# A change to a kernel

A Trainium2 kernel in Tile. Each change is traced through the code before it is run; then its result is given, and at the end why.

## The inputs

From the reference program:

~~~python
D_MODEL = 1024
BATCH = 1
SEQ = 512
DEPTH = 1
CHUNK = 64
GM_GROUPS = 8
GM_GROUP_DIM = D_MODEL // GM_GROUPS
GM_WIDTH = GM_GROUPS * GM_GROUP_DIM
GM_BLOCK = 128
DN_HEADS = 8
DN_DK = 128
DN_DV = 128
DN_KEY = DN_HEADS * DN_DK
DN_VAL = DN_HEADS * DN_DV
DN_CONV = 4
MOE_GROUPS = 4
MOE_EXPERTS_PER_GROUP = 8
N_EXPERTS = MOE_GROUPS * MOE_EXPERTS_PER_GROUP
MOE_TOPK = 2
D_EXPERT = D_MODEL // 2
MOE_BLOCK = 128
LN_EPS = 1e-5
RMS_EPS = 1e-6
L2_EPS = 1e-6
DEEPNORM_ALPHA = (2 * DEPTH) ** 0.25
DEEPNORM_BETA = (8 * DEPTH) ** -0.25
IN_SIZES = (2 * GM_WIDTH, 2 * DN_KEY + DN_VAL, DN_VAL, DN_HEADS, DN_HEADS, D_MODEL, D_MODEL)
IN_WIDTH = 2 * GM_WIDTH + 2 * DN_KEY + 2 * DN_VAL + 2 * DN_HEADS + 2 * D_MODEL
N_META = 16
GRID_W = 64
HEAD_DIM = 128
N_Q_HEADS = 8
N_KV_HEADS = 2
Q_GROUP = N_Q_HEADS // N_KV_HEADS
Q_WIDTH = N_Q_HEADS * HEAD_DIM
KV_WIDTH = N_KV_HEADS * HEAD_DIM
RNN_WIDTH = D_MODEL
RNN_BLOCKS = 8
RNN_BLOCK = RNN_WIDTH // RNN_BLOCKS
CONV_W = 4
def setup_inputs(seed=0):
    out = dict(first_inputs(seed))
    for name, value in second_inputs(seed + 1).items():
        if name != "x":
            out[name + "_2"] = value
    return out
def setup_inputs(seed=0):
    import zlib
    import numpy as np
    out = dict(_drawn_inputs(seed))
    spreads = {}
    factors = {'b_in': 8.0,
     'gm_ln_g': 8.0,
     'gm_ln_b': 22.889,
     'gm_b_s': 7.467,
     'dn_norm_w': 8.0,
     'b_rg': 8.0,
     'b_re': 8.0,
     'rg_ba_2': 38.795,
     'rg_bx_2': 8.0,
     'q_norm_g_2': 8.0,
     'k_norm_g_2': 8.0}
    for name, (base, spread) in spreads.items():
        noise = np.random.default_rng([zlib.crc32(name.encode()), seed]).standard_normal(out[name].shape)
        drawn = base * np.exp(spread * noise) if base else spread * noise
        out[name] = __import__('jax').numpy.asarray(drawn.astype(out[name].dtype))
    for name, factor in factors.items():
        out[name] = (out[name] * factor).astype(out[name].dtype)
    return out
~~~

## The kernel

This version passes the check below. Parts that the changes do not touch are left out, as marked.

~~~python
import math
from contextlib import ExitStack
import numpy as np
import concourse.bass as bass
import concourse.tile as tile
from concourse import mybir
from concourse._compat import with_exitstack
FT = mybir.dt.float32
FR = mybir.dt.float32r
I32 = mybir.dt.int32
BF = mybir.dt.bfloat16
AF = mybir.ActivationFunctionType
# ... lines 13 to 16 left out
S = 512
D = 1024
NT = 4
NK = 8
NH = 8
ALPHA = 2.0 ** 0.25
LN_EPS = 1e-5
EPS = 1e-6
FREE = (AF.Copy, AF.Identity, AF.Square)
MAGIC = float(0x5F3759DF)
TOKS = [slice(t * 128, (t + 1) * 128) for t in range(NT)]
# ... lines 28 to 30 left out
META = 16
# ... lines 32 to 37 left out
def weave(chain, others):
    for f in others:
        next(chain, None)
# ... lines 41 to 45 left out
def by_turns(x):
    return x.rearrange("p (s c) -> p c s", s=2)
def unturned(x):
    return x.rearrange("p (c s) -> p s c", s=2)
def split_views(hi, lo, raw):
    st = [z.rearrange("p k (s c) -> p k s c", s=2) for z in (hi, lo)]
    return st, raw.rearrange("p k (c s) -> p k s c", s=2), [z.rearrange("p k (s c) -> p k c s", s=2) for z in (hi, lo)]
class Net:
    def __init__(self, tc, I, out, dbg=None):
        self.tc, self.nc, self.I, self.out = tc, tc.nc, I, out
# ... lines 56 to 58 left out
    def pool(self, ctx, name, bufs=1, **kw):
        return ctx.enter_context(self.tc.tile_pool(name=name, bufs=bufs, **kw))
    def act(self, out, in_, func, **kw):
        ins = self.nc.scalar.activation(out, in_, func, **kw)
        if func not in FREE:
            if self.last_act is not None:
                self.tc.add_manual_dep(ins.ins, self.last_act.name,
                                       mybir.DependencyInfo(mybir.DependencyClass.NoSync, mybir.DependencyReason.DATA),
                                       reason="order of activation tables")
            self.last_act = ins.ins
        return ins
# ... lines 70 to 72 left out
    def rsqrt_steps(self, y, x, n):
# ... lines 74 to 78 left out
        yield
        for _ in range(3):
            if n == 1:
                nc.vector.scalar_tensor_tensor(a, y, xh, y, op0=OP.mult, op1=OP.mult)
            else:
                nc.vector.tensor_tensor(a, y, y, OP.mult)
                yield
                nc.vector.tensor_tensor(a, a, xh, OP.mult)
            yield
            nc.vector.scalar_tensor_tensor(y, a, 1.5, y, op0=OP.add, op1=OP.mult)
            yield
    def root(self, y, ss, scale, eps):
        self.act(y, ss, AF.Sqrt, scale=scale, bias=self.eps[eps])
    def inv_steps(self, y, ss, scale, eps, n, root=True):
# ... lines 93 to 98 left out
        yield
        nc.vector.reciprocal(y, y)
        yield
        if n == 1:
            nc.vector.scalar_tensor_tensor(a, y, xh, y, op0=OP.mult, op1=OP.mult)
        else:
            nc.vector.tensor_tensor(a, y, y, OP.mult)
            yield
            nc.vector.tensor_tensor(a, a, xh, OP.mult)
        yield
        nc.vector.scalar_tensor_tensor(y, a, 1.5, y, op0=OP.add, op1=OP.mult)
        yield
    def ln_stats(self, xs, eps, mv, rstd):
        nc, sm = self.nc, self.small
        n = len(xs)
        for i, x in enumerate(xs):
            st = sm.tile([128, 2, 6], FT, name="bn_st")
            for j in range(2):
                nc.vector.bn_stats(st[:, j, :], x[:, j * 512:(j + 1) * 512])
            nc.vector.bn_aggr(mv[:, i, :], st.rearrange("p a b -> p (a b)"))
# ... lines 119 to 121 left out
    def split(self, hi, lo, x):
        self.act(hi, x, AF.Copy)
        self.nc.vector.tensor_tensor(lo, x, hi.bitcast(FT), OP.subtract)
# ... lines 125 to 129 left out
    def wchunk(self, wap, r0, nk, c0, ncol):
        raw = self.wraw_load(wap, r0, nk, c0, ncol)
        hi = self.whl.tile([128, nk, ncol], FR, name="whi")
        lo = self.whl.tile([128, nk, ncol], FR, name="wlo")
        if ncol == 512:
            st, raw, hl = split_views(hi, lo, raw)
            self.split(*st, raw)
            return hl
        self.split(hi, lo, raw)
# ... lines 139 to 141 left out
        raw = self.wraw.tile([128, nk, ncol], FT, name="raw")
        self.nc.sync.dma_start(raw, dram(wap, r0 * W + c0, [[W, 128], [128 * W, nk], [1, ncol]]))
        return raw
    def mm3(self, out, whi, wlo, xhi, xlo, first, last):
        nc = self.nc
        nc.tensor.matmul(out, whi, xhi, start=first, stop=False)
        nc.tensor.matmul(out, whi, xlo, start=False, stop=False)
        nc.tensor.matmul(out, wlo, xhi, start=False, stop=last)
    def dense_fm(self, wap, c0, xT):
        xhi, xlo = xT
        hi, lo = self.wchunk(wap, 0, NK, c0, 128)
        ps = self.psA.tile([128, 512], FT, name="psA")
        for k in range(NK):
            self.mm3(ps, hi[:, k, :], lo[:, k, :], by_turns(xhi[:, k, :]), by_turns(xlo[:, k, :]), k == 0, k == NK - 1)
# ... lines 156 to 164 left out
    def dense_tok(self, ws, xT, toks):
        for tok in toks:
            M = tok.stop - tok.start
            ps = self.psA.tile([128, 512], FT, name="psA")
            n = 2 * len(ws)
            for k in range(n):
                hi, lo = ws[k // 2]
                xhi, xlo = self.rows_of(xT, k, tok)
                self.mm3(ps[:M], xhi, xlo, hi[:, k % 2, :], lo[:, k % 2, :], k == 0, k == n - 1)
            yield ps
    def bcast(self, pool, ap, n, name, offset=0):
# ... lines 176 to 182 left out
        raw = self.small.tile([rows, 128], FT, name="rows")
# ... lines 184 to 187 left out
        ps = self.psB.tile([128, 512], FT, name="psB")
# ... lines 189 to 210 left out
    def block1(self, octx, mctx):
        nc, tc, I = self.nc, self.tc, self.I
        hctx = ExitStack()
        hp = self.pool(hctx, "hp", side="right")
        hT = hp.tile([128, NK, S], FR, name="hT_hi"), hp.tile([128, NK, S], FR, name="hT_lo")
# ... lines 216 to 240 left out
    def small_columns(self, c1):
        I = self.I
        b_in = I["b_in"]
        self.vec = self.columns(c1, [(b_in, 0, 48), (b_in, 6160, 16), (I["dn_norm_w"], 0, 1)], "vec")
        self.cw = self.columns(c1, [(I["dn_conv_w"], 0, 96)], "cw")
    def layer_in(self, ctx, gp, v, hT):
        nc, I = self.nc, self.I
# ... lines 248 to 254 left out
        raw = lambda k: self.wraw_load(w_in, k * 256, 2, 1024, 512)
# ... lines 256 to 266 left out
        st = vp.tile([128, 2, 6], FT, name="xst")
        mv = vp.tile([128, 2], FT, name="xmv")
        neg, mean, ve, rs = (vp.tile([128, NT], FT, name=f"x_{n}") for n in ("neg", "mean", "ve", "rs"))
        lo, ws = {}, []
        def split_w(n):
            st, r, hl = split_views(*(self.whl.tile([128, 2, 512], FR, name=m) for m in ("whi", "wlo")), raws[n])
            ws.append(hl)
            self.act(st[0], r, AF.Copy)
            return lambda: V.tensor_tensor(st[1], r, st[0].bitcast(FT), OP.subtract)
        def stats(t):
            one = slice(t, t + 1)
# ... lines 278 to 280 left out
        def norm(t):
            one = slice(t, t + 1)
# ... lines 283 to 297 left out
        def mm(t):
            ps = self.psA.tile([128, 512], FT, name="psA")
            w = [[z[:, j, :] for z in hl] for hl in ws for j in range(2)]
            xs = [self.rows_of(hT, k, TOKS[t]) for k in range(NK)]
            n = NK if t else 2
            for k0 in range(0, NK, n):
                for i in range(2):
                    for k in range(k0, k0 + n):
                        nc.tensor.matmul(ps, xs[k][i], w[k][0], start=(i == k == 0), stop=False)
            def rest():
                for k in range(NK):
                    nc.tensor.matmul(ps, xs[k][0], w[k][1], start=False, stop=(k == NK - 1))
                return lambda: V.tensor_tensor(v[:, t, :512], ps, self.bv[:, :512], OP.add)
            return rest
        with self.tc.manual_schedule(engines={E.PE, E.DVE, E.Activation}):
            self.act(self.small.tile([128, 1], FT, name="warm"), self.eps[EPS], AF.Sqrt)
            for j in range(2):
                V.bn_stats(st[:, j, :], x[0][:, j * 512:(j + 1) * 512])
            V.bn_aggr(mv, st.rearrange("p a b -> p (a b)"))
# ... lines 317 to 351 left out
    def gmlp_v(self, v, half, ws, hT, t):
        nc = self.nc
        cs = slice(half * 512, (half + 1) * 512)
        for ps in self.dense_tok(ws, hT, TOKS[t:t + 1]):
            nc.vector.tensor_tensor(v[:, t, cs], ps, self.bv[:, cs], OP.add)
            self.act(v[:, t, cs], v[:, t, cs], AF.Gelu)
# ... lines 358 to 363 left out
    def ln_apply(self, x, mean, rstd, g, b):
        nc = self.nc
        nc.vector.scalar_tensor_tensor(x, x, mean, g, op0=OP.subtract, op1=OP.mult)
        for i in range(2):
            c = slice(i * 512, (i + 1) * 512)
            nc.vector.scalar_tensor_tensor(x[:, c], x[:, c], rstd, b[:, c], op0=OP.mult, op1=OP.add)
    def columns_of(self, x, hi, lo, tok):
        nc = self.nc
        M = x.shape[0]
        for k0 in (0, 4):
# ... lines 374 to 376 left out
            ks = slice(k0, k0 + 4)
            self.split(hi[:, ks, tok], lo[:, ks, tok], ps[:, :, :M])
    def gmlp(self, ctx, gp, v, hT):
        nc, I = self.nc, self.I
# ... lines 381 to 386 left out
        ws = gp.tile([128, NK, 128], FT, name="gm_ws")
        nc.sync.dma_start(ws, I["gm_w_s"][0].rearrange("g t s -> t g s"))
        for g0 in range(0, NK, 4):
            ps = self.psB.tile([128, 512], FT, name="psB")
            for g in range(4):
                nc.tensor.transpose(ps[:, g * 128:(g + 1) * 128], ws[:, g0 + g, :], self.ident)
            nc.vector.tensor_copy(wT[:, g0:g0 + 4, :], ps.rearrange("p (g t) -> p g t", g=4))
        nc.vector.memset(wT[64:128, :, 0:64], 0.0)
        ws = [self.wchunk(w_in, k * 128, 2, 1536, 512) for k in range(0, NK, 2)]
        for t in range(NT):
            self.gmlp_v(v, 1, ws, hT, t)
        for t in range(NT):
            self.layer_norm(v[:, t, :], lg, lb)
        yhi = gp.tile([128, NK, S], FR, name="ya_hi")
        ylo = gp.tile([128, NK, S], FR, name="ya_lo")
        for g in range(NK):
            pu = self.dense_fm(w_in, g * 128, hT)
            u = tp.tile([128, S], FT, name="gm_u")
            self.act(halves(u), pu, AF.Gelu, bias=self.vec[:, g:g + 1])
# ... lines 406 to 415 left out
            self.split(yhi[:, g, :], ylo[:, g, :], sf)
# ... lines 417 to 421 left out
    def delta(self, dp, hT, vb):
        nc, I = self.nc, self.I
# ... lines 424 to 426 left out
        kd, at = ([t[n // 2][:, n % 2] for n in range(NT)] for t in (kd2, at2))
# ... lines 428 to 434 left out
        with ExitStack() as c:
# ... lines 436 to 439 left out
            for k in range(NK):
                self.mm3(ps[:16, :], hi[:, k, :], lo[:, k, :], hT[0][:, k, :], hT[1][:, k, :],
# ... lines 442 to 454 left out
            self.act(C["beta"], ab[:, :, 8:16], AF.Sigmoid)
# ... lines 456 to 491 left out
            for m in range(24):
                pq = self.dense_fm(w_in, 2048 + m * 128, hT)
                xc = tp.tile([128, 3 + S], FT, name="xc")
                nc.vector.memset(xc[:, 0:3], 0.0)
                self.act(halves(xc[:, 3:]), pq, AF.Identity, bias=self.vec[:, 16 + m:17 + m])
                yc = tp.tile([128, S], FT, name="yc")
                nc.vector.tensor_scalar(yc, xc[:, 3:], self.cw[:, 72 + m:73 + m], None, op0=OP.mult)
                for j in range(3):
                    nc.vector.scalar_tensor_tensor(yc, xc[:, j:j + S], self.cw[:, 24 * j + m:24 * j + m + 1], yc,
                                                   op0=OP.mult, op1=OP.add)
                if m < 16:
                    s, h = (1 if m < 8 else 0), m % 8
                    dst = qk[:, h, s, :]
                    self.act(dst, yc, AF.Silu)
                    sq = tp.tile([128, S], FT, name="sq")
                    self.act(sq, dst, AF.Square)
# ... lines 508 to 537 left out
            for n in range(NT):
                tok = slice(n * 128, (n + 1) * 128)
# ... lines 540 to 591 left out
        with ExitStack() as c:
# ... lines 593 to 603 left out
            st = t1.tile([128, NH, 128], FT, name="Sst")
            r_ = t1.tile([128, NH, 128], FT, name="rr")
            vn = t1.tile([128, NH, 128], FT, name="vn")
            def inverse(n):
# ... lines 608 to 610 left out
                for b in range(4):
                    bs = slice(32 * b, 32 * b + 32)
# ... lines 613 to 620 left out
                for h0 in range(0, NH, 4):
                    hs = slice(h0, h0 + 4)
# ... lines 623 to 644 left out
            def chunk(n, Y):
                tok = slice(n * 128, (n + 1) * 128)
                for h0 in range(0, NH, 4):
                    hs = slice(h0, h0 + 4)
                    if n == 0:
                        rhs = vb[:, 0, :, :]
                    else:
                        ps = self.psB.tile([128, 4, 128], FT, name="psB")
                        for j in range(4):
                            nc.tensor.matmul(ps[:, j, :], qk[:, h0 + j, 0, tok], st[:, h0 + j, :], start=True, stop=True)
# ... lines 655 to 664 left out
                    for j in range(4):
                        h = h0 + j
                        if n:
                            nc.tensor.matmul(po[:, j, :], qk[:, h, 1, tok], st[:, h, :], start=True, stop=False)
                        nc.tensor.matmul(po[:, j, :], at[n][:, h, :], vn[:, h, :], start=(n == 0), stop=True)
                    if n < NT - 1:
# ... lines 671 to 673 left out
                        if n == 0:
                            nc.vector.tensor_copy(st[:, hs, :], ps)
                        else:
                            for j in range(4):
                                h = h0 + j
                                nc.vector.scalar_tensor_tensor(st[:, h, :], st[:, h, :], C["cd"][:, n, h:h + 1],
# ... lines 680 to 692 left out
            def turned(n, yhi, ylo):
                z = tp.tile([128, NH, 128], FT, name="mz")
                nc.sync.dma_start(z, self.zt_d.rearrange("h p s -> p h s")[:, :, n * 128:(n + 1) * 128])
                for h0 in range(0, NH, 4):
                    hs = slice(h0, h0 + 4)
# ... lines 698 to 700 left out
                    nc.vector.scalar_tensor_tensor(z[:, hs, :], ps, self.vec[:, 64:65], z[:, hs, :],
                                                   op0=OP.mult, op1=OP.mult)
                    self.split(yhi[:, n % 2, hs, :], ylo[:, n % 2, hs, :], z[:, hs, :])
            def gate(dst, c0, b0, func):
                for m in range(NK):
                    z = tp.tile([128, S], FT, name="zs")
                    self.act(halves(z), self.dense_fm(w_in, c0 + m * 128, hT), func, bias=self.vec[:, b0 + m:b0 + m + 1])
                    nc.scalar.dma_start(dst[m], z)
            gate(self.zt_d, 5120, 40, AF.Silu)
            yb = []
            for n in range(NT):
                chunk(n, inverse(n))
                if n % 2:
                    y = [dp.tile([128, 2, NH, 128], FR, name=f"{m}{n // 2}") for m in ("at", "kd")]
# ... lines 715 to 717 left out
            gate(self.gb_d, 7184, 56, AF.Sigmoid)
            gate(self.ga_d, 6160, 48, AF.Sigmoid)
        return yb
    def merge_b(self, tp, yb, mhi, mlo):
        nc, I = self.nc, self.I
        for m in range(NK):
# ... lines 724 to 730 left out
            for i, (yhi, ylo) in enumerate(yb):
                for k in range(NK):
                    self.mm3(pb[:, i * 256:(i + 1) * 256], hi[:, k, :], lo[:, k, :],
# ... lines 734 to 739 left out
            self.split(mhi[:, m, :], mlo[:, m, :], pa)
            if m < MW:
                self.ahead(1)
    def merge(self, ctx, mctx, mhi, mlo):
        nc, I = self.nc, self.I
# ... lines 745 to 751 left out
        self.whl = self.pool(ctx, "whl", 4, side="right")
# ... lines 753 to 763 left out
        ps = self.psB.tile([128, 512], FT, name="psB")
# ... lines 765 to 773 left out
        ws = [self.wchunk(I["w_o"][0], k * 128, 2, 512, 512) for k in range(0, NK, 2)]
        self.ahead(MW2 - 2)
        E = mybir.EngineType
        st = vp.tile([128, NT, 2, 6], FT, name="l1st")
        mv = vp.tile([128, NT, 2], FT, name="l1mv")
        rs = self.nrs[:, 0, :]
        halves = [slice(j * 512, (j + 1) * 512) for j in range(2)]
        y = {}
        def bn(t, j):
            V.bn_stats(st[:, t, j, :], res[:, t, halves[j]])
        def head(t, ps):
# ... lines 785 to 787 left out
            V.bn_aggr(m, st[:, t].rearrange("p a b -> p (a b)"))
# ... lines 789 to 819 left out
        with self.tc.manual_schedule(engines={E.PE, E.DVE, E.Activation}):
# ... lines 821 to 823 left out
            for t, ps in enumerate(self.dense_tok(ws, (mhi, mlo), TOKS)):
# ... lines 825 to 852 left out
    def first_of(self, p, val, best, io, shape):
# ... lines 854 to 860 left out
        oh = p.tile(shape, FT, name="ro_oh", bufs=4)
# ... lines 862 to 884 left out
        ps = self.psB.tile([128, 512], FT, name="psB")
# ... lines 886 to 975 left out
        be = big[1][:, 512:1024].rearrange("p (b e) -> p b e", e=32)[:, :NOV]
# ... lines 977 to 996 left out
    def chunk(self, i):
        if not self.order:
            up, down = (lambda p, ws=ws: [(w, r, 2 * p + j) for w in ws for r in range(2) for j in range(2)]
                        for ws in (("w1", "w3"), ("w2",)))
# ... lines 1001 to 1048 left out
    def moe(self, pctx):
        nc, tc, I = self.nc, self.tc, self.I
        w1, w3, w2 = I["w1"][0], I["w3"][0], I["w2"][0]
        self.psums(pctx, 4, 4)
        with ExitStack() as ctx:
# ... lines 1054 to 1085 left out
            def back(tp, tok):
                M = tok.shape[0]
                PT = tp.tile([128, S], FR, name="PT")
                nc.vector.tensor_scalar(PT[:M], iot[:M], tok, None, op0=OP.is_equal)
                return PT
            def up(tp, XT, es, load):
                M = CAP * len(es)
                h = []
                for w in (0, 1):
                    ps = self.psB.tile([128, 512], FT, name="psB")
                    for r0 in range(0, NK, 4):
                        ws = [load(w, e, r0) for e in es]
                        for k in range(4):
                            for i in range(len(es)):
                                w_ = ws[i][k] if isinstance(ws[i], list) else ws[i][:, k, :]
# ... lines 1101 to 1104 left out
                sl = tp.tile([128, 512], FT, name="sl", bufs=1)
# ... lines 1106 to 1110 left out
            def turn(tp, sl, hT=None):
# ... lines 1112 to 1115 left out
                if hT is None:
                    hT = tp.tile([128, 4, 128], FT, name="hbT", bufs=1)[:, :, :M]
                self.act(hT, ps[:, :4 * M].rearrange("p (k m) -> p k m", k=4), AF.Copy)
                return hT
            def down(tp, hT, es, tok, load):
# ... lines 1121 to 1123 left out
                for r0 in range(0, 4, 2):
                    ws = [load(2, e, r0) for e in es]
                    for k in range(2):
                        for half in range(2):
                            for i in range(len(es)):
                                nc.tensor.matmul(pys[half][CAP * i:CAP * (i + 1), :],
                                                 hT[:, r0 + k, CAP * i:CAP * (i + 1)],
                                                 ws[i][:, k, half * 512:(half + 1) * 512],
# ... lines 1132 to 1136 left out
            def outs(tp, PT, M):
                return *(tp.tile([128, D], FR, name=n, bufs=1) for n in ("yhi", "ylo")), PT, M
            def out(part, ps, gs, half):
                yhi, ylo, _, M = part
                cs = slice(half * 512, (half + 1) * 512)
                self.act(yhi[:M, cs], ps[:M], AF.Copy, scale=gs[:M])
                nc.vector.scalar_tensor_tensor(ylo[:M, cs], ps[:M], gs[:M], yhi[:M, cs].bitcast(FT),
                                               op0=OP.mult, op1=OP.subtract)
            def add(part, t, half):
                yhi, ylo, PT, M = part
                ps = self.psA.tile([128, 512], FT, name="psA")
                cs = slice(half * 512, (half + 1) * 512)
                a = PT[:M, TOKS[t]]
                nc.tensor.matmul(ps, a, by_turns(yhi[:M, cs]), start=True, stop=False)
                nc.tensor.matmul(ps, a, by_turns(ylo[:M, cs]), start=False, stop=True)
# ... lines 1152 to 1161 left out
            def last(tp, hT, tok):
                V, E = nc.vector, mybir.EngineType
                PT, gs = tok
                with tc.manual_schedule(engines={E.PE, E.DVE, E.Activation}):
                    st = self.small.tile([128, 2, 6], FT, name="bn_st")
# ... lines 1167 to 1169 left out
                    def bn(j):
                        V.bn_stats(st[:, j, :], self.res[:, 0, j * 512:(j + 1) * 512])
                    def mm(ps, ws, ks):
                        for k in ks:
                            for i in range(2):
                                c = slice(CAP * i, CAP * (i + 1))
                                nc.tensor.matmul(ps[c, :], hT[:, k, c], ws[i][:, k, :], start=(k == 0), stop=(k == 3))
# ... lines 1177 to 1179 left out
                    ws = [self.next_chunk() for _ in range(2)]
                    mm(pys[1], ws, (0, 1))
                    add(part, 0, 0)()
                    bn(0)
                    mm(pys[1], ws, (2, 3))
# ... lines 1185 to 1189 left out
                    V.bn_aggr(mv, st.rearrange("p a b -> p (a b)"))
# ... lines 1191 to 1232 left out
            self.ahead_into(ODD[0], [tp.tile([128, S], FR, name="PT").bitcast(FT) for _ in range(2)] + [
                tp.tile([128, 512], FT, name="sl", bufs=1),
                tp.tile([128, 4, 128], FT, name="hbT", bufs=1).rearrange("p k m -> p (k m)")])
            self.ahead(MW3)
            self.ahead_into(ODD[1], [tp.tile([128, D], FR, name=n, bufs=1).bitcast(FT) for n in ("yhi", "ylo")])
# ... lines 1238 to 1289 left out
        nc, I = self.nc, self.I
# ... lines 1291 to 1297 left out
        ps = self.psB.tile([128, 512], FT, name="psB")[:, :NK * META].rearrange("p (k m) -> p k m", k=NK)
# ... lines 1299 to 1303 left out
    def meta_kv(self, tp, raws, meanwhile):
        nc = self.nc
        ps = self.psA.tile([128, 512], FT, name="psA")
# ... lines 1307 to 1311 left out
        part = tp.tile([128, 512], FT, name="kvpart", bufs=1)
        nc.vector.tensor_copy(part, ps)
        meanwhile()
        ps = self.psA.tile([128, 512], FT, name="psA")
        nc.tensor.matmul(ps[:META], self.msel, part, start=True, stop=True)
        return ps
    def block2(self, rctx, pctx):
        nc, I = self.nc, self.I
        T = META + S
        h = self.res
        octx = ExitStack()
        self.wraw = self.pool(octx, "wraw", 4, side="right")
        bp = self.pool(octx, "b2c", side="right")
        self.h2_d = self.dr.tile([NT, 128, D], FT, name="h2_d")
        self.q_d = self.dr.tile([NH, 128, S], FT, name="q_d")
        with ExitStack() as ctx:
            gp = self.pool(ctx, "kv", side="right")
            kv = self.kv_tiles(gp)
            xctx = ctx.enter_context(ExitStack())
            xp = self.pool(xctx, "xn", side="right")
            xT = (xp.tile([128, NK, T], FR, name="xn_hi"), xp.tile([128, NK, T], FR, name="xn_lo"))
            with ExitStack() as c:
                vec, cl = self.vec2, self.cl
                self.norm_kvq(c, h, xT, kv, gp)
            rctx.close()
            ga, rn = ([gp.tile([128, S], FT, name=f"{m}{n}") for n in range(NK)] for m in ("ga", "rn"))
            self.whl = self.pool(xctx, "whl", 2, side="right")
            pctx.close()
            pctx = ExitStack()
            self.psums(pctx, 2, 2, 2)
            w_out = I["w_out_2"][0]
            mix = []
            with ExitStack() as c:
                rp = self.pool(c, "rnl", 2)
                tp = self.pool(c, "atl", 2)
                c.enter_context(self.tc.manual_schedule(engines={mybir.EngineType.PE}))
                x = self.rnn_x(rp, 0, vec, xT)
                a0 = st0 = old = None
                for n in range(NK):
                    a = self.attention(tp, n, kv, rn, ga, gp, mix)
                    g = self.gates(rp, n, xT, rn, ga)
                    if n + 1 < NK:
# ... lines 1354 to 1365 stand in the diff
                            r0 = self.rnn(rp, n - 1, cl, st0, rn)
                            next(r0)
                        next(a)
                        if n + 1 < NK:
                            x = self.rnn_x(rp, n + 1, vec, xT)
                        next(g)
                        if n + 1 < NK:
                            next(a)
                        if n:
                            next(r0)
# ... lines 1376 to 1382 stand in the diff
                        next(g)
                        next(a)
                        if n:
                            r0 = self.rnn(rp, n - 1, cl, st0, rn)
                            next(r0)
                        next(a)
                        next(g)
                        next(g)
                        if n + 1 < NK:
                            x = self.rnn_x(rp, n + 1, vec, xT)
                        if n + 1 < NK:
                            next(a)
                        if n:
                            next(r0)
                        if n:
                            next(a0)
                    a0, st0 = a, st
                for _ in self.rnn(rp, n, cl, st, rn):
                    pass
                pd = None
                pss = []
                for k in range(0, NK, 2):
                    if k == 2:
                        next(a0)
                        next(a0)
                    hi, lo = self.wchunk(w_out, k * 128, 2, 0, 512)
                    if k == 0:
                        next(a0)
                        for _ in range(2):
                            pd = self.psD.tile([128, 2, 512], FT, name="psD")
                            pss += [pd[:, 0, :], pd[:, 1, :]]
                    for t in range(NT):
                        self.tm_step(pss[t], hi, lo, mix, k, TOKS[t], NK)
            xctx.close()
# ... lines 1417 to 1430 left out
    def tm_step(self, ps, hi, lo, xT, k0, tok, n):
        for j in range(hi.shape[1]):
            k = k0 + j
            xhi, xlo = self.rows_of(xT, k, tok)
            self.mm3(ps, xhi, xlo, hi[:, j, :], lo[:, j, :], k == 0, k == n - 1)
# ... lines 1436 to 1446 left out
    def kv_tiles(self, p):
        T = META + S
        return dict(khi=p.tile([128, 2, T], FR, name="kThi"), klo=p.tile([128, 2, T], FR, name="kTlo"),
                    vhi=p.tile([128, NT + 1, 256], FR, name="v_hi"), vlo=p.tile([128, NT + 1, 256], FR, name="v_lo"),
                    qs=p.tile([128, NT, NH], FT, name="qs"))
    def norm_kvq(self, c, h, xT, kv, gp):
        nc, I = self.nc, self.I
# ... lines 1454 to 1456 left out
        self.whl = self.pool(c, "whl", 4)
# ... lines 1458 to 1461 left out
        toks = [slice(0, META)] + [slice(META + t * 128, META + (t + 1) * 128) for t in range(NT)]
# ... lines 1463 to 1470 left out
        rt = p1.tile([128, 2, NT, 128], FT, name="rp")
# ... lines 1472 to 1476 left out
        xn, pk, ws, wq = {}, {}, [], []
        def split_kv(n):
            st, r, hl = split_views(*(self.whl.tile([128, 2, 512], FR, name=m) for m in ("whi", "wlo")), raws[n])
            ws.append(hl)
            self.act(st[0], r, AF.Copy)
            return lambda: V.tensor_tensor(st[1], r, st[0].bitcast(FT), OP.subtract)
        def stats(t):
            one = slice(t, t + 1)
# ... lines 1485 to 1489 left out
        def chain(*cols):
            cs = [self.inv_steps(rs[:, i, t:t + 1], ve[:, i, t:t + 1], 1.0 / D, EPS if i else LN_EPS, 1,
                                 False)
                  for i, t in cols]
            for _ in zip(*cs):
                yield
        def apply(t):
            x, r = h[:, t, :], rs[:, 0, t:t + 1]
            def last():
                V.scalar_tensor_tensor(x[:, 512:], x[:, 512:], r, lb[:, 512:], op0=OP.mult, op1=OP.add)
                self.dbg("h2_%d" % t, x)
                xn[t] = p1.tile([128, D], FT, name="xn_tok", bufs=2)
# ... lines 1502 to 1509 left out
        def cols(i, x):
            out = []
            M = x.shape[0]
            for k0 in (0, 4):
# ... lines 1514 to 1516 left out
                k8 = slice(k0, k0 + 4)
# ... lines 1518 to 1521 left out
        def mm(i, ws, split=False):
# ... lines 1523 to 1527 left out
            for hi, lo in ws:
                for j in range(hi.shape[1]):
                    xhi, xlo = self.rows_of(xT, k, toks[i])
                    if split:
# ... lines 1532 to 1534 left out
                    else:
                        self.mm3(ps[:M], xhi, xlo, hi[:, j, :], lo[:, j, :], k == 0, k == NK - 1)
# ... lines 1537 to 1541 left out
            return (ps, rest) if split else ps
        def go(i, ws):
            return [lambda: pk.update({i: mm(i, ws)})]
# ... lines 1545 to 1559 left out
        def split_q(n):
            raw = self.wraw_load(w_in, 2 * n * 128, 2, 0, 512)
            out = []
            for j in range(2):
                st, r, hl = split_views(*(gp.tile([128, 1, 512], FR, name=f"{m}{2 * n + j}") for m in ("ga", "rn")),
                                        raw[:, j:j + 1, :])
                self.act(st[0], r, AF.Copy)
                out.append(lambda st=st, r=r: V.tensor_tensor(st[1], r, st[0].bitcast(FT), OP.subtract))
                wq.append(hl)
            return out
        with self.tc.manual_schedule(engines={E.PE, E.DVE, E.Activation}):
            first, late = self.late
            wl = [split_kv(n) for n in range(2)]
            next(first)
            x, r = h[:, 0, :], rs[:, 0, 0:1]
            xn[0] = p1.tile([128, D], FT, name="xn_tok", bufs=2)
            sq = p.tile([128, 2], FT, name="nsq")
            halves = [slice(0, 512), slice(512, D)]
            for hc in halves:
                V.scalar_tensor_tensor(x[:, hc], x[:, hc], mean[:, 0:1], lg[:, hc], op0=OP.subtract, op1=OP.mult)
                next(first)
# ... lines 1581 to 1600 left out
            pk[1], rest = mm(1, ws, True)
# ... lines 1602 to 1621 left out
            go(2, ws)[0]()
# ... lines 1623 to 1641 left out
            go(3, ws)[0]()
# ... lines 1643 to 1647 left out
            self.split(xT[0][:, :, :META], xT[1][:, :, :META], self.xmeta[:, :, :META])
            go(4, ws)[0]()
# ... lines 1650 to 1654 left out
        with self.tc.manual_schedule(engines={E.PE}):
            for f in put_kv(3):
                f()
            def keys(hd):
# ... lines 1659 to 1665 left out
                self.split(khi[:, hd, META:], klo[:, hd, META:], ps.rearrange("p t c -> p (t c)"))
                self.split(khi[:, hd, :META], klo[:, hd, :META], ps2[:, :META])
# ... lines 1668 to 1678 left out
            ws = [self.wchunk(w_in, k * 128, 2, 512, 512) for k in range(0, NK, 2)]
            for t in range(NT):
                ps = mm(t + 1, ws)
# ... lines 1682 to 1688 left out
    def rope_gain_steps(self, p, t, g, name):
        nc = self.nc
        rp = p.tile([128, 2, NT, 128], FT, name="rp" + name)
        g4 = g.rearrange("p (a s f) -> p s a f", a=2, s=2)
        t5, r5 = (z[:, 1].rearrange("p t (a s f) -> p s t a f", a=2, s=2) for z in (t, rp))
        self.rope_tabs[name] = rp[:, 0], rp[:, 1]
        return [lambda: nc.vector.tensor_tensor(rp[:, 0], t[:, 0], g[:, None, :].to_broadcast([128, NT, 128]), OP.mult)
# ... lines 1696 to 1711 left out
        V.scalar_tensor_tensor(out, out, 1.0, z, op0=OP.add, op1=OP.mult)
        V.tensor_scalar(out, out, 2.0, None, op0=OP.mult)
    def rope_steps(self, tp, x, nh, c, s, out):
        nc = self.nc
        x3 = x.rearrange("p (h d) -> p h d", h=nh)
        o3 = out.rearrange("p (h d) -> p h d", h=nh)
        b = tp.tile([128, nh * 128], FT, name="rope_b%d" % nh)
        x5 = x.rearrange("p (h a s f) -> p s h a f", h=nh, a=2, s=2)
        b5 = b.rearrange("p (h a s f) -> p s h a f", h=nh, a=2, s=2)
        s5 = s.rearrange("p (a s f) -> p s a f", a=2, s=2)
        return [lambda i=i: nc.vector.tensor_tensor(b5[:, i], x5[:, 1 - i],
                                                    s5[:, i, None].to_broadcast([128, nh, 2, 32]), OP.mult)
                for i in range(2)
                ] + [lambda: nc.vector.tensor_tensor(o3, x3, c[:, None, :].to_broadcast([128, nh, 128]), OP.mult),
                     lambda: nc.vector.tensor_tensor(out, out, b, OP.add)]
    def rope(self, *args):
        for f in self.rope_steps(*args):
            f()
    def rnn_start(self, p, vec):
        nc = self.nc
        x = vec[:, 72:88]
        cl = p.tile([128, 2, 16], FT, name="cl")
        y = p.tile([128, 16], FT, name="cl_y")
        c = cl[:, 0, :]
        nc.vector.scalar_tensor_tensor(y, x, -1.0, x, op0=OP.mult, op1=OP.min)
        self.act(y, y, AF.Exp)
        self.log1p_unit(p, c, y, 16)
        nc.vector.tensor_scalar(y, x, 0.0, None, op0=OP.min)
        nc.vector.tensor_tensor(c, y, c, OP.subtract)
        nc.vector.tensor_scalar(c, c, 8.0, None, op0=OP.mult)
        nc.vector.tensor_scalar(cl[:, 1, :], c, -1.0, None, op0=OP.mult)
        return cl
    def rnn_x(self, p, n, vec, xT):
        nc, I = self.nc, self.I
# ... lines 1746 to 1756 stand in the diff
            js = slice(j * H, (j + 1) * H)
            ps = self.psA.tile([128, 512], FT, name="psA")
            for k in range(NK):
                self.mm3(ps[:, :H], hi[:, k, :], lo[:, k, :], by_turns(nhi[:, k, js]), by_turns(nlo[:, k, js]),
                         k == 0, k == NK - 1)
            self.act(halves(xr[:, 2 + j * H:2 + (j + 1) * H]), unturned(ps[:, :H]), AF.Copy)
        c = p.tile([128, T], FT, name="xc")
        nc.vector.tensor_scalar(c, xr[:, 0:T], vec[:, n:n + 1], vec[:, 32 + n:33 + n], op0=OP.mult, op1=OP.add)
# ... lines 1765 to 1789 stand in the diff
        real = (xT[0][:, :, META:], xT[1][:, :, META:])
        ps = self.dense_fm(w_in, 3584 + n * 128, real)
        yield
        self.act(halves(ga[n]), ps, AF.Tanh, scale=0.5)
        yield
        g = rn[n]
        self.act(halves(g), self.dense_fm(w_in, 4608 + n * 128, real), AF.Tanh, scale=0.5)
        yield
        ps = self.dense_fm(w_in, 2560 + n * 128, real)
        x = p.tile([128, S], FT, name="grx")
        self.act(halves(x), ps, AF.Copy)
        y = p.tile([128, S], FT, name="gry")
        self.act(halves(y), ps, AF.Square)
        yield
        nc.vector.tensor_scalar(y, y, 0.044715, 1.0, op0=OP.mult, op1=OP.add)
        nc.vector.tensor_tensor(y, y, x, OP.mult)
        self.act(y, y, AF.Tanh, scale=math.sqrt(2.0 / math.pi))
        nc.vector.scalar_tensor_tensor(y, y, 1.0, x, op0=OP.add, op1=OP.mult)
        nc.vector.scalar_tensor_tensor(g, g, 1.0, y, op0=OP.add, op1=OP.mult)
        yield
    def rnn(self, p, n, cl, st, rn):
        nc = self.nc
        T = META + S
        rg, ig = st
        u = p.tile([128, 2, T], FT, name="th", bufs=1)
        for d in range(2):
            q = 8 * d + n
            r, t = rg[:, d, :], u[:, d, :]
            self.act(t, r, AF.Tanh, scale=cl[:, 1, q:q + 1])
            self.act(r, r, AF.Exp, scale=cl[:, 0, q:q + 1])
            a2 = p.tile([128, T], FT, name="a2", bufs=1)
            self.act(a2, r, AF.Square)
            nc.vector.scalar_tensor_tensor(t, a2, 1.0, t, op0=OP.add, op1=OP.mult)
        yield
        for d in range(2):
            self.act(u[:, d, :], u[:, d, :], AF.Sqrt, scale=0.0625)
        for d in range(2):
            t, g, r = u[:, d, :], ig[:, d, :], rg[:, d, :]
# ... lines 1828 to 1834 left out
        yield
    def attention(self, tp, h, kv, rn, ga, gp, mix):
        nc = self.nc
        H = (META + S) // 2
        khi, klo, vhi, vlo, qs = (kv[n] for n in ("khi", "klo", "vhi", "vlo", "qs"))
        g = h // 4
        qf = tp.tile([128, S], FT, name="qf")
        nc.sync.dma_start(qf, self.q_d[h])
        q = [tp.tile([128, S], FR, name="q" + n) for n in ("hi", "lo")]
        self.split(*q, qf)
        Phi = tp.tile([128, NT + 1, S], FR, name="PThi", bufs=1)
        Plo = tp.tile([128, NT + 1, S], FR, name="PTlo", bufs=1)
        def weights(t):
            tok = TOKS[t]
            ps = self.psD.tile([128, 2, 512], FT, name="psD")
            for j in range(2):
                js = slice(j * H, (j + 1) * H)
                self.mm3(ps[:, j, :H], q[0][:, tok], q[1][:, tok], by_turns(khi[:, g, js]), by_turns(klo[:, g, js]), True, True)
            m = tp.tile([128, 1], FT, name="m", bufs=4)
            nc.vector.tensor_reduce(m, ps[:, :, :H], AX.XY, OP.max)
            nc.vector.scalar_tensor_tensor(m, m, -1.0, qs[:, t, h:h + 1], op0=OP.mult, op1=OP.mult)
            pr = tp.tile([128, 2, H], FT, name="pr", bufs=3)
            s = tp.tile([128, 1], FT, name="s", bufs=4)
            self.act(pr.rearrange("p a (s c) -> p a s c", s=2), ps[:, :, :H].rearrange("p a (c s) -> p a s c", s=2), AF.Exp, bias=m,
# ... lines 1859 to 1863 left out
        def turned(w):
            for t, ps, pf in w:
                pm = ps[:META, 0, H:H + 128]
                nc.tensor.transpose(pm, pf[:, 0:META], self.ident)
                self.split(Phi[:META, 0, TOKS[t]], Plo[:META, 0, TOKS[t]], pm)
            for t, ps, pf in w:
# ... lines 1870 to 1872 left out
                self.split(Phi[:, 1:, TOKS[t]], Plo[:, 1:, TOKS[t]], pt)
        for t in (0, 2):
            w = [weights(t), weights(t + 1)]
            yield
            turned(w)
            if t == 0:
                yield
        yield
        po = self.psB.tile([128, 512], FT, name="psB")
        vs = slice(g * 128, (g + 1) * 128)
        for b in range(NT + 1):
            M = 128 if b else META
            self.mm3(po, vhi[:M, b, vs], vlo[:M, b, vs], by_turns(Phi[:M, b, :]), by_turns(Plo[:M, b, :]), b == 0, b == NT)
        o = tp.tile([128, S], FT, name="ao")
        nc.vector.scalar_tensor_tensor(halves(o), halves(ga[h]), 1.0, unturned(po), op0=OP.add, op1=OP.mult)
        yield
        nc.vector.tensor_tensor(o, o, rn[h], OP.add)
        self.dbg("mix%d" % h, o)
        mix.append([gp.tile([128, S], FR, name=f"{m}{h}") for m in ("ga", "rn")])
        self.split(*mix[h], o)
        yield
    def mix_out(self, octx, ctx, mix, h):
        nc, I = self.nc, self.I
# ... lines 1896 to 1899 left out
        hT = (p.tile([128, NK, S], FR, name="hn_hi"), p.tile([128, NK, S], FR, name="hn_lo"))
        ss, rs = (p.tile([128, NT], FT, name=f"mo_{m}") for m in "sr")
        whl = self.pool(octx, "whlf", 2)
        self.whl = self.pool(ctx, "whl", 4, side="right")
# ... lines 1904 to 1906 left out
        ws = [self.wchunk(I["w_out_2"][0], k * 128, 2, 512, 512) for k in range(0, NK, 2)]
        self.whl = whl
        wf = [self.wchunk(I["w_ffn_in_2"][0], 0, NK, m * 128, 128) for m in (0, NF)]
        xs, lo = {}, []
        def cols(t):
            out = []
            for k0 in (0, 4):
                ps = self.psB.tile([128, 4, 128], FT, name="psB")
                for k in range(4):
                    nc.tensor.transpose(ps[:, k, :], xs[t][:, (k0 + k) * 128:(k0 + k + 1) * 128], self.ident)
# ... lines 1917 to 1920 left out
        with self.tc.manual_schedule(engines={E.PE, E.DVE, E.Activation}):
            for t, ps in enumerate(self.dense_tok(ws, mix, TOKS)):
                x, one = h[:, t, :], slice(t, t + 1)
                V.tensor_tensor(x[:, 512:], x[:, 512:], ps, OP.add)
                self.dbg("hB%d" % t, x)
                xs[t] = tp.tile([128, D], FT, name="hn_tok")
                self.act(xs[t], x, AF.Square, accum_out=ss[:, one])
                self.root(rs[:, one], ss[:, one], 1.0 / D, EPS)
                weave(self.inv_steps(rs[:, one], ss[:, one], 1.0 / D, EPS, 1, False), cols(t - 1) if t else [])
                V.scalar_tensor_tensor(xs[t], x, rs[:, one], n2, op0=OP.mult, op1=OP.mult)
            first = [self.psA.tile([128, 512], FT, name="psA") for _ in wf]
            for half in range(2):
# ... lines 1933 to 1935 left out
                tok = slice(half * 256, (half + 1) * 256)
                for ps, (hi, lo) in zip(first, wf):
                    for k in range(NK):
                        self.mm3(ps[:, tok], hi[:, k, :], lo[:, k, :], hT[0][:, k, tok], hT[1][:, k, tok],
                                 k == 0, k == NK - 1)
        return hT, first
    def ffn(self, ctx, h, hT, first):
        nc, I = self.nc, self.I
# ... lines 1944 to 1946 left out
        f = (fp.tile([128, NF, S], FR, name="f_hi"), fp.tile([128, NF, S], FR, name="f_lo"))
        for m in range(NF):
# ... lines 1949 to 1953 left out
            self.split(f[0][:, m, :], f[1][:, m, :], g)
        for half in range(2):
            cs = slice(half * 512, (half + 1) * 512)
            pss = self.dense_tm(w_o, half * 512, f, nk=NF)
            for t in range(NT):
                o = tp.tile([128, 512], FT, name="fo", bufs=4)
                nc.vector.tensor_tensor(o, pss[t], h[:, t, cs], OP.add)
                nc.sync.dma_start(self.out[0, t * 128:(t + 1) * 128, cs], o)
class Queries:
    def __init__(self, net, p, tp, kv, tabs):
        self.net, self.p, self.tp, self.qs = net, p, tp, kv["qs"]
        self.cs, self.sn = tabs
    def put(self, half, t, ps):
# ... lines 1967 to 1977 left out
        net.rope(self.tp, ps, 4, self.cs[:, t, :], self.sn[:, t, :], self.qr[:, t, :])
# ... lines 1979 to 1991 left out
        qf = qs.rearrange("p t h -> p (t h)")
# ... lines 1993 to 2010 left out
def body(tc, I, out, dbg=None):
# ... lines 2012 to 2015 left out
_INS = [
    "x", "ln_in_g", "ln_in_b", "w_in", "b_in", "gm_ln_g", "gm_ln_b", "gm_w_s", "gm_b_s", "dn_conv_w", "dn_a_log",
    "dn_dt_bias", "dn_norm_w", "w_pa", "w_pb", "w_o", "ln1_g", "ln1_b", "w_rg", "b_rg", "w_re", "b_re", "w1", "w3",
    "w2", "ln2_g", "ln2_b", "meta_tokens_2", "norm1_g_2", "w_in_2", "conv_w_2", "conv_b_2", "rg_wa_2", "rg_ba_2",
    "rg_wx_2", "rg_bx_2", "rg_lambda_2", "q_norm_g_2", "k_norm_g_2", "w_out_2", "norm2_g_2", "w_ffn_in_2",
# ... lines 2021 to 2028 left out
    I = {name: nc.dram_tensor("in_" + name, a.shape, mybir.dt.from_np(a.dtype), kind="ExternalInput").ap()
         for name, a in arrays.items()}
# ... lines 2031 to 2035 left out
~~~

## The check

Each version is built for the chip and then run in the instruction-level simulator with its race detector on. The run must end, and the outputs must be finite and agree with the reference within bounds. A version can fail by a data race, a semaphore race, a deadlock, NaN or inf, wrong values, a read of memory that it has not written, or a refusal by the build. The simulator fills memory that was never written with NaN and refuses most reads of bytes that still belong to an earlier tile. Tile gives a tile its slot at its first write; tiles of one tag take their slots in the order in which the code first writes them, while other ready work may be reordered; a deadlock over slots is found when the kernel is built. The race detector takes semaphore waits and drains, with what follows from them, as order. Queue order serves between TensorE's matmuls and transposes, except in the row-tile case below; on another engine it does not order a compute instruction's write after an earlier compute instruction's read, whatever the distance. It also counts as data races, when nothing orders them, two engines on one PSUM bank and 32-partition quadrant, reads included; two matmuls from different row tiles of one tiling mode into one bank and quadrant; and two Pool instructions in which different Q7 cores both read or both write the same 16 partitions, the cores being counted from each operand's start partition. A wait on an engine's compute instruction covers its earlier compute instructions. Most reads of SBUF or PSUM bytes last written under another tensor's name are refused, padding included.

## Change 1, to the kernel above

~~~diff
--- before.py
+++ after.py
@@ -1354,12 +1354,14 @@
                         next(g)
                         if n:
                             next(a0)
-                        st = self.rnn_gates(rp, n, vec, x)
                         if old:
                             next(old)
                         next(g)
+                        rg = self.rnn_gates(rp, n, vec, x)
+                        st = next(rg)
                         next(a)
                         next(g)
+                        next(rg)
                         next(a)
                         next(g)
                         if n:
@@ -1376,7 +1378,10 @@
                             old = a0
                     else:
                         next(g)
-                        st = self.rnn_gates(rp, n, vec, x, lambda: next(a0))
+                        rg = self.rnn_gates(rp, n, vec, x)
+                        st = next(rg)
+                        next(a0)
+                        next(rg)
                         next(old)
                         next(g)
                         next(a)
@@ -1746,11 +1751,14 @@
         T = META + S
         H = T // 2
         nhi, nlo = xT
-        wg = p.tile([128, 2, 2, 128], FT, name="wg")
-        nc.sync.dma_start(wg[:, 0], I["rg_wa_2"][0, :, n].rearrange("d c e -> c d e"))
-        nc.sync.dma_start(wg[:, 1], I["rg_wx_2"][0, :, n].rearrange("d c e -> c d e"))
+        ws = [p.tile([128, 2, 2, 128], FR, name="wg" + m, bufs=1) for m in ("hi", "lo")]
+        wg = ws[1].bitcast(FT)
+        nc.gpsimd.dma_start(wg[:, 0], I["rg_wa_2"][0, :, n].rearrange("d c e -> c d e"))
+        nc.gpsimd.dma_start(wg[:, 1], I["rg_wx_2"][0, :, n].rearrange("d c e -> c d e"))
+        self.split(*ws, wg)
         hi, lo = self.wchunk(I["w_in_2"][0], 0, NK, 1536 + n * 128, 128)
-        xr = p.tile([128, T + 3], FT, name="xr")
+        xs = p.tile([128, T + 3], FR, name="xr")
+        xr = xs.bitcast(FT)
         nc.vector.memset(xr[:, 0:2], 0.0)
         nc.vector.memset(xr[:, T + 2:], 0.0)
         for j in range(2):
@@ -1765,25 +1773,30 @@
         for j in range(1, 4):
             nc.vector.scalar_tensor_tensor(c, xr[:, j:j + T], vec[:, 8 * j + n:8 * j + n + 1], c,
                                            op0=OP.mult, op1=OP.add)
-        return c, wg
-    def rnn_gates(self, p, n, vec, x, meanwhile=lambda: None):
+        cs = xs[:, 0:T], p.tile([128, T], FR, name="xclo", bufs=1)
+        self.split(*cs, c)
+        return c, cs, ws
+    def rnn_gates(self, p, n, vec, x):
         nc = self.nc
         T = META + S
         H = T // 2
-        c, wg = x
+        c, (chi, clo), (whi, wlo) = x
         rg = p.tile([128, 2, T], FT, name="rg")
         ig = p.tile([128, 2, T], FT, name="ig")
         for d in range(2):
-            if d:
-                meanwhile()
             for w, dst, bias in ((0, rg, 40), (1, ig, 56)):
                 ps = self.psD.tile([128, 2, 512], FT, name="psD")
                 for j in range(2):
-                    nc.tensor.matmul(ps[:, j, :H], wg[:, w, d, :], c[:, j * H:(j + 1) * H], start=True, stop=True)
-                self.act(dst[:, d, :].rearrange("p (a b) -> p a b", a=2), ps[:, :, :H], AF.Sigmoid,
+                    js = slice(j * H, (j + 1) * H)
+                    self.mm3(ps[:, j, :H], whi[:, w, d, :], wlo[:, w, d, :], by_turns(chi[:, js]), by_turns(clo[:, js]),
+                             True, True)
+                self.act(dst[:, d, :].rearrange("p (a s c) -> p a s c", a=2, s=2),
+                         ps[:, :, :H].rearrange("p a (c s) -> p a s c", s=2), AF.Sigmoid,
                          bias=vec[:, bias + 8 * d + n:bias + 8 * d + n + 1])
+            if d == 0:
+                yield rg, ig
         nc.vector.tensor_tensor(ig, ig, c[:, None, :].to_broadcast([128, 2, T]), OP.mult)
-        return rg, ig
+        yield
     def gates(self, p, n, xT, rn, ga):
         nc = self.nc
         w_in = self.I["w_in_2"][0]
~~~

### Trace

1. The diff, hunk by hunk.
 - Loop, branch `n + 1 < NK`: the single `rnn_gates` call becomes a generator. Its first step comes after `next(old)` and a `next(g)`; its second comes after one `next(a)` and a `next(g)`. Touches the order of `psD` and `psA` tiles on PE.
 - Loop, `else` branch (n = 7): the `meanwhile` callback becomes `next(rg)`, `next(a0)`, `next(rg)`.
 - `rnn_x`, weights: `wg` (FT, two buffers) becomes `wghi`/`wglo` (FR, `bufs=1`). Raw data is loaded into `wglo` by gpsimd DMAs, then split in place. `xr` becomes an FR tile with an FT view.
 - `rnn_x`, tail: `c` is split into `xs[:, 0:T]` and a new tag `xclo`, `bufs=1`.
 - `rnn_gates`: one fp32 matmul per half becomes `mm3` with turned columns; the activation reads them back unturned; a yield is placed after d = 0 and another at the end.

2. Weights. `self.split(*ws, wg)` writes hi by ScalarE Copy from `wglo`'s view, then VectorE writes `lo = x - hi` over `x`. Input and output are the same elements at the same address, in the same mode, so nothing is shifted. ScalarE's read comes before VectorE's write, and VectorE also reads hi, so it has to wait for ScalarE. Both DMAs write the whole [128, 2, 2, 128] range before the split, with equal 4-byte source and destination dtypes and no cast. The tile stays under its own name. The data side closes.

3. Does `bufs=1` on `wghi`/`wglo` and `xclo` block? `rnn_x(n + 1)` stands after `next(a)` number three of iteration n, and both steps of `rg` stand before it. The matmuls that read the old weights and `clo` are therefore earlier in PE order than anything that needs the new ones. This closes.

4. Does overwriting `xr` with chi spoil the convolution? The tap loop reads `xr[:, j:j + T]` for j = 1..3 into `c`. The split comes after it, and ScalarE's Copy reads the finished `c`, so it must wait for the last VectorE tap, which is also the last reader of `xr`. Bytes T..T+2 keep padding and no matmul reads them. This closes.

5. Shapes. T = 16 + 512 = 528, H = 264, half of that 132. `by_turns(chi[:, js])` puts element s·132 + c in output column 2c + s. The activation views PSUM as `(c s) -> s c` and `dst` as `(a s c)` with 2·2·132 = 528, so every value returns to its place. Each half writes 264 fp32 = 1056 bytes in its own 2 KiB bank. The first matmul of each `mm3` has start true, which by the Trainium skill's PSUM page clears bits for that bank only, and j = 0 and j = 1 lie in different banks. Values are right.

6. Space: `wg` took 2 × 2048 bytes per partition, and `wghi` plus `wglo` take the same 4096. `xclo` adds 2112 bytes. The growth is small and the total cannot be formed from the lines printed.

7. Slots of `psD`. The pool is set by `self.psums(pctx, 2, 2, 2)`, whose body is left out. A `psD` tile is [128, 2, 512] fp32, which is two banks. PSUM has 8 banks per partition. With two one-bank `psA`, two one-bank `psB` and two `psD`, the sum is 2 + 2 + 4 = 8. A third `psD` would need ten. The final loop also takes two `psD` tiles at once for `pss`, so two is the count.

8. How long does attention hold them? Its steps are:
 - 1: `weights(0)`, `weights(1)`, then yield.
 - 2: `turned(w)`, then yield.
 - 3: `weights(2)`, `weights(3)`, then yield.
 - 4: `turned(w)`, then yield.
 - 5: `po` from `psB`.
 - 6: the mix.
 Each `weights` takes a `psD` tile. `turned` executes `pm = ps[:META, 0, H:H + 128]` and transposes into it, with columns 264..391, past the scores. So the same `psD` tile is still in use at step 2, and both slots are occupied between steps 1 and 2. The final loop agrees: it calls `next(a0)` (step 4) before asking for its two `psD` tiles.

9. Old order for n = 0: all four gate tiles, then `next(a)` step 1, `next(g)` with `psA` only, `next(a)` step 2. No `psD` request stood between steps 1 and 2.

10. New order for n = 0, by hand:
 - `next(g)`, `next(g)`: `psA` only.
 - `st = next(rg)`: d = 0, tiles G0 and G1 in slots 0 and 1. Both are freed by their Sigmoid activations.
 - `next(a)`: `weights(0)` takes slot 0, `weights(1)` takes slot 1.
 - `next(g)`: `psA`.
 - `next(rg)`: d = 1, tile G2 is first written by `mm3` on PE. No slot is free.
 - `next(a)`: `turned` transposes into slots 0 and 1, and only after `split` reads them can they be released.

11. Could the scheduler put the transposes first? The loop runs under `manual_schedule(engines={mybir.EngineType.PE})`, so PE keeps the written order. G2's matmul precedes the transposes on PE, waits for a slot, and the slot waits for those transposes. Tiles of one tag are also first written in code order, so G2 cannot be skipped. Lines 1859 to 1863 and 1870 to 1872 are left out, but the printed write to `pm` alone keeps the tiles alive. The cycle is closed.

12. Remaining place, n = 7: first `next(rg)`, then `next(a0)` as step 5 on `psB`, then `next(rg)`. The attention of n = 6 finished step 4 in its own iteration, so no `psD` is held there. That branch is sound.

13. Weighing: operands, layout, weight reuse and the `xr` overlay hold. The wait of step 10 occurs at the first trip on every schedule and would be found while slots are assigned at build. The forecast is a deadlock over `psD`.

Verdict before the run: it deadlocks (chance of passing: 4 in 100).

### Result

The version deadlocked.

~~~text
DeadlockException: Deadlock detected!
Tile xr_9664 (needed by I-9665, InstMemset from kernel.py::1762) is waiting for a slot of tag 'xr' (without tag= or offset=, a tile's tag is its name) of pool 'rnl' (bufs=2); all of that tag's slots are held by xr_9016, xr_9313.
Tile wglo_9302 (needed by I-9303, InstDMACopy from kernel.py::1756) is waiting for a slot of tag 'wglo' (without tag= or offset=, a tile's tag is its name) of pool 'rnl' (bufs=1); all of that tag's slots are held by wglo_9005.
Tile qf_10561 (needed by I-10562, InstDMACopy from kernel.py::1855) is waiting for a slot of tag 'qf' (without tag= or offset=, a tile's tag is its name) of pool 'atl' (bufs=2); all of that tag's slots are held by qf_10197, qf_9833.
Tile qhi_9835 (needed by I-9837, InstActivation from kernel.py::62) is waiting for a slot of tag 'qhi' (without tag= or offset=, a tile's tag is its name) of pool 'atl' (bufs=2); all of that tag's slots are held by qhi_9131, qhi_9471.
Tile psD_9199 (needed by I-9200, InstMatmult from kernel.py::147) is waiting for a slot of tag 'psD' (without tag= or offset=, a tile's tag is its name) of pool 'psD' (bufs=2); all of that tag's slots are held by psD_9137, psD_9152.
Tile whi_9403 (needed by I-9405, InstActivation from kernel.py::62) is waiting for a slot of tag 'whi' (without tag= or offset=, a tile's tag is its name) of pool 'whl' (bufs=2); all of that tag's slots are held by whi_9238, whi_9309.
Tile raw_9760 (needed by I-9761, InstDMACopy from kernel.py::143) is waiting for a slot of tag 'raw' (without tag= or offset=, a tile's tag is its name) of pool 'wraw' (bufs=4); all of that tag's slots are held by raw_9401, raw_9507, raw_9576, raw_9658.
If the tiles on a line above must be live at the same time, raise bufs= for their tag or give some of them another tag.
  line 2045, in kernel: with tile.TileContext(nc) as tc:
~~~

## Trying a fix

Step 10 found this fault. `psD_9199`, wanted by the `InstMatmult` at line 147, is tile G2; `psD_9137` and `psD_9152`, the holders of both slots, are those of `weights(0)` and `weights(1)`. G2 can come after the second `next(a)`, which also keeps the gates in two parts.

~~~diff
--- before.py
+++ after.py
@@ -1362,6 +1362,6 @@
                         next(a)
                         next(g)
+                        next(a)
                         next(rg)
-                        next(a)
                         next(g)
                         if n:
~~~

The transposes of `turned` now precede G2 on PE, so both slots come free before the d = 1 gates, and these are finished before the third `next(a)` asks for two more. `rnn_x(n + 1)` and the reader of `st` still come later, so the one-buffer weights and `xclo` are safe. What remains is numeric or race faults that the build never reached. Passing is likely. Chance of passing: 82 in 100.

The patched version was refused by the build.

~~~text
DOES NOT COMPILE: [INTERNAL_ERROR] [NCC_INLA001] Unhandled exception with message: === BIR verification failed ===
Reason: Instruction output is consumed by FP32r matmult I-9114 but is not rounded to FP32r
Instruction: I-9044
Opcode: Activation
Instruction Source: (Activation: I-9044)Source Kernel "kernel:"File "kernel.py",line 62
Output index: 0
Argument AP:
Access Pattern: [[531,128],[1,264]]
Offset: 2
Memory Location: {xr_9016}@SB<0,25600>(128x2124)#Internal DebugInfo: <xr_9016||[128, 531]>
[cut]
~~~

### A second try, on top of the first

The deadlock is gone, so the first cause held; a fault that it hid now shows. The cut message names Activation I-9044, an fp32 write of 264 elements at offset 2 of `xr_9016`. That is the Copy of the half j = 0 through `xr`, the FT view. `xs[:, 0:T]` later holds chi, which FP32r matmult I-9114 consumes. The verifier evidently charges the earlier unrounded writer of those bytes too, although `split` overwrites them, so step 4's overlay is refused. The repair needs a rounded tile whose only writer is `split`. Under tag `xr` it uses that tag's second slot, with no added space. `wglo` has the same slip, a raw load through an FT view of a matmul operand; a `raw` slot can take that load.

~~~diff
--- before.py
+++ after.py
@@ -1753,11 +1753,10 @@
         nhi, nlo = xT
         ws = [p.tile([128, 2, 2, 128], FR, name="wg" + m, bufs=1) for m in ("hi", "lo")]
-        wg = ws[1].bitcast(FT)
+        wg = self.wraw.tile([128, 2, 2, 128], FT, name="raw")
         nc.gpsimd.dma_start(wg[:, 0], I["rg_wa_2"][0, :, n].rearrange("d c e -> c d e"))
         nc.gpsimd.dma_start(wg[:, 1], I["rg_wx_2"][0, :, n].rearrange("d c e -> c d e"))
         self.split(*ws, wg)
         hi, lo = self.wchunk(I["w_in_2"][0], 0, NK, 1536 + n * 128, 128)
-        xs = p.tile([128, T + 3], FR, name="xr")
-        xr = xs.bitcast(FT)
+        xr = p.tile([128, T + 3], FT, name="xr")
         nc.vector.memset(xr[:, 0:2], 0.0)
         nc.vector.memset(xr[:, T + 2:], 0.0)
@@ -1774,5 +1773,5 @@
             nc.vector.scalar_tensor_tensor(c, xr[:, j:j + T], vec[:, 8 * j + n:8 * j + n + 1], c,
                                            op0=OP.mult, op1=OP.add)
-        cs = xs[:, 0:T], p.tile([128, T], FR, name="xclo", bufs=1)
+        cs = p.tile([128, T], FR, name="xchi", tag="xr"), p.tile([128, T], FR, name="xclo", bufs=1)
         self.split(*cs, c)
         return c, cs, ws
~~~

Each matmul operand is now written only by `split`, in FR. Tag `xr` holds `xr` and `xchi` in turn: `xr(n + 1)` waits for the taps of n, `xchi(n + 1)` for gates that precede it on PE, so no cycle forms. The 2048-byte load fits a 4096-byte `raw` slot and frees it after its split. The risk left is a race or numeric fault that no build has yet reached; passing is likely. Chance of passing: 85 in 100.

The patched version passed the check.

The run confirms the moved `next(rg)` and the separate tiles as one version; it was not run on a chip. It cures both faults. Given up are the d = 1 gates between attention's steps 1 and 2, and both in-place overlays. `xr` and `xchi` now share two slots, and gate weights share `raw` with other loads. That `wglo` had "the same slip" is unproven: the message names only `xr`, and no run tested that hunk alone.

## Why change 1 failed

Two rules decide. For the deadlock: a tile keeps its slot until its last use, and under `manual_schedule(engines={mybir.EngineType.PE})` a slot cannot be freed by PE work that stands after the matmul waiting for it. The first half comes from Tile's slots, the second from the code. Before the change, all four gate tiles came ahead of attention's step 1, so no request for `psD` fell between steps 1 and 2.

The second fault was hidden by the first, since no instruction reached the verifier. Its rule comes from the refusal: the output of an instruction that an FP32r matmul is taken to consume must be rounded to FP32r. Here a later rounded write over the same bytes did not satisfy it. Before the change, `xr` was an FT tile that no matmul read, and the gates multiplied the fp32 tiles `c` and `wg`.

On a chip. The build stops while the instructions are being ordered, so no program exists and nothing reaches a chip.

The trace in hindsight. The forecast of a deadlock was right, and steps 10 and 11 decided it. Step 7 rested on the left-out body of `psums`; the message settles its count, `bufs=2`. Step 3 holds: the line for `wglo` is a consequence, and the patched version passes with `bufs=1` on the weights and `xclo`.

Step 4 and step 13 went too far. The order of reads and writes that step 4 gives for the overlay is sound, but the build refuses the overlay, because an unrounded Copy writes, through an FT view, the same tile that an FP32r matmul later reads. Step 4 also says that T..T+2 keep padding, while columns T and T+1 of `xr` hold values that the Copy activations wrote and only column T+2 is zeroed; no matmul reads any of the three. Step 2 closed the data side of the weights without asking about rounding; no run shows whether that load would have been refused. Step 12's finding for n = 7 fits the patched version, which keeps that branch's order.

To carry over. When a helper becomes a generator whose steps are interleaved with another's under a fixed PE order, list for each shared PSUM tag which tiles are still used after each yield, and check that no new request for that tag falls while every slot is held by a tile whose last use is, or waits for, work ordered after that request. When an FP32r operand shares one tile with fp32 data, check also, for every instruction that writes that tile, whether it rounds.
